# A change to a kernel

A Trainium2 kernel in Tile for eight cores. Each change is traced through the code before it is run; then its result is given, and at the end why.

## The inputs

From the reference program:

~~~python
D_MODEL = 1024
BATCH = 1
SEQ = 1024
DEPTH = 1
PLE_DIM = 256
HG_HEADS = 4
HG_DK = 128
HG_DV = 128
HG_KW = HG_HEADS * HG_DK
HG_VW = HG_HEADS * HG_DV
HG_CHUNK = 64
FOX_HEADS = 8
FOX_DH = 64
FOX_W = FOX_HEADS * FOX_DH
FOX_BLOCK = 128
D_FF = ((-(-8 * D_MODEL // 3) + 255) // 256) * 256
EPS = 1e-6
OFF_HG_Q = 0
OFF_HG_F = OFF_HG_Q + HG_KW
OFF_HG_I = OFF_HG_F + HG_KW
OFF_HG_G = OFF_HG_I + HG_VW
OFF_FOX_Q = OFF_HG_G + HG_VW
OFF_FOX_K = OFF_FOX_Q + FOX_W
OFF_FOX_V = OFF_FOX_K + FOX_W
OFF_FOX_F = OFF_FOX_V + FOX_W
OFF_GATE = OFF_FOX_F + FOX_HEADS
IN_COLS = OFF_GATE + 2 * D_MODEL
kernel_name = "hgrn2_fox_gated_hybrid"
_drawn_inputs = setup_float32
def setup_float32(seed: int = 0) -> dict:
    key = jax.random.key(0)
    ks = jax.random.split(key, 24)
    f32 = jnp.float32
    def w(k, shape, fan_in):
        return jax.random.normal(k, shape, f32) * (fan_in ** -0.5)
    def gain(k, shape):
        return 1.0 + 0.02 * jax.random.normal(k, shape, f32)
    return {
        "x": jax.random.normal(ks[0], (BATCH, SEQ, D_MODEL), f32),
        "p": jax.random.normal(ks[1], (DEPTH, BATCH, SEQ, PLE_DIM), f32),
        "norm_mix_g": gain(ks[2], (DEPTH, D_MODEL)),
        "w_in": w(ks[3], (DEPTH, D_MODEL, IN_COLS), D_MODEL),
        "hg_lb_logits": 0.1 * jax.random.normal(ks[4], (DEPTH + 1, HG_KW), f32),
        "hg_onorm_g": gain(ks[5], (DEPTH, HG_DV)),
        "fox_f_bias": jax.random.uniform(ks[6], (DEPTH, FOX_HEADS), f32, minval=1.0, maxval=4.0),
        "fox_q_norm_g": gain(ks[7], (DEPTH, FOX_DH)),
        "fox_k_norm_g": gain(ks[8], (DEPTH, FOX_DH)),
        "w_branch_a": w(ks[9], (DEPTH, HG_VW, D_MODEL), HG_VW),
        "w_branch_b": w(ks[10], (DEPTH, FOX_W, D_MODEL), FOX_W),
        "w_out": w(ks[11], (DEPTH, D_MODEL, D_MODEL), D_MODEL),
        "norm_ffn_g": gain(ks[12], (DEPTH, D_MODEL)),
        "w_ffn_gate": w(ks[13], (DEPTH, D_MODEL, D_FF), D_MODEL),
        "w_ffn_up": w(ks[14], (DEPTH, D_MODEL, D_FF), D_MODEL),
        "w_ffn_down": w(ks[15], (DEPTH, D_FF, D_MODEL), D_FF),
        "norm_ple_g": gain(ks[16], (DEPTH, D_MODEL)),
        "w_ple_gate": w(ks[17], (DEPTH, D_MODEL, D_MODEL), D_MODEL),
        "w_ple_proj": w(ks[18], (DEPTH, PLE_DIM, D_MODEL), PLE_DIM),
    }
def setup_float32(seed=0):
    import zlib
    import numpy as np
    out = dict(_drawn_inputs(seed))
    spreads = {}
    factors = {'norm_mix_g': 5.052,
     'hg_lb_logits': 8.0,
     'hg_onorm_g': 7.57,
     'fox_q_norm_g': 8.0,
     'fox_k_norm_g': 8.0,
     'norm_ffn_g': 14.751,
     'norm_ple_g': 200.0,
     'w_ple_gate': 22.848,
     'p': 8.0,
     'w_ple_proj': 8.0}
    for name, (base, spread) in spreads.items():
        noise = np.random.default_rng([zlib.crc32(name.encode()), seed]).standard_normal(out[name].shape)
        drawn = base * np.exp(spread * noise) if base else spread * noise
        out[name] = __import__('jax').numpy.asarray(drawn.astype(out[name].dtype))
    for name, factor in factors.items():
        out[name] = (out[name] * factor).astype(out[name].dtype)
    return out
def setup_inputs():
    return {k: jnp.asarray(v).astype(jnp.bfloat16) for k, v in setup_float32(0).items()}
~~~

## The kernel

This version passes the check below.

~~~python
import numpy as np
import ml_dtypes
import concourse.bass as bass
import concourse.tile as tile
from concourse import mybir
from concourse.replica_groups import PhysicalAddress, get_dma_mask_from_physical, logical_to_physical_core_id
BF = mybir.dt.bfloat16
FH = mybir.dt.float16
F32 = mybir.dt.float32
U8 = mybir.dt.uint8
AF = mybir.ActivationFunctionType
ALU = mybir.AluOpType
AX = mybir.AxisListType
EPS = 1e-6
def input_shard_spec():
    return {}
def _tables():
    i = np.arange(128)
    s, t = i[:, None], i[None, :]
    neg = -1e30
    idn = np.eye(128, dtype=np.float32)
    mask_n = np.where(t > s, neg, 0.0)
    mask_t = np.where(t < s, neg, 0.0)
    bfc = np.concatenate([idn, mask_n, mask_t], 1).astype(ml_dtypes.bfloat16)
    fhc = idn.astype(np.float16)
    tri = (s <= t).astype(np.float32)
    f32c = np.concatenate([tri, np.ones((128, 128), np.float32)], 1)
    m8 = (s // 16 == t // 16) & (s % 16 < 8) & (t % 16 >= 8)
    d8 = (s // 8 == t // 8) & (s <= t)
    u8c = np.concatenate([m8, d8], 1).astype(np.uint8)
    half = (np.arange(8) >= 4).astype(np.float32).reshape(1, 8)
    return bfc, fhc, f32c, u8c, half
def kernel(tc, ins, outs):
    nc = tc.nc
    V, S, P, T = nc.vector, nc.scalar, nc.gpsimd, nc.tensor
    pid = nc.partition_id()
    half = pid // 4
    oth = ((pid + 4) % 8) // 4
    head = pid % 4
    out = outs[0]
    D = bass.ds
    x = ins["x"][0]
    w_in = ins["w_in"][0]
    bfc_d, fhc_d, f32c_d, u8c_d, half_d = [nc.inline_tensor(a, name=n) for a, n in zip(_tables(), ["c_bf", "c_fh", "c_f32", "c_u8", "c_half"])]
    from contextlib import ExitStack
    st = ExitStack()
    with st:
        const = st.enter_context(tc.tile_pool(name="const", bufs=1))
        ring = st.enter_context(tc.tile_pool(name="ring", bufs=10))
        ps = st.enter_context(tc.tile_pool(name="ps", bufs=1, space=bass.MemoryType.PSUM))
        mix = ExitStack()
        mx = mix.enter_context(tc.tile_pool(name="mix", bufs=1, side="right"))
        early = ExitStack()
        ea = early.enter_context(tc.tile_pool(name="early", bufs=1))
        def psm():
            return ps.tile([128, 512], F32, name="m", tag="m", bufs=5)
        def pst(dt=FH):
            return ps.tile([128, 8, 128], dt, name="t", tag="t", bufs=2)
        bfc = const.tile([128, 384], BF, name="bfc")
        fhc = const.tile([128, 128], FH, name="fhc")
        f32c = const.tile([128, 256], F32, name="f32c")
        u8c = const.tile([128, 256], U8, name="u8c")
        halfc = const.tile([128, 1], F32, name="halfc")
        gainr = const.tile([26, 128], BF, name="gainr")
        gain = const.tile([128, 26], F32, name="gain")
        xo = const.tile([128, 1024], BF, name="xo")
        po = const.tile([128, 256], BF, name="po")
        fqg = const.tile([128, 64], BF, name="fqg")
        fkg = const.tile([128, 64], BF, name="fkg")
        gg = const.tile([128, 64], F32, name="gg")
        fb = const.tile([128, 1], BF, name="fb")
        ong = const.tile([128, 128], BF, name="ong")
        idb, idh = bfc[:, 0:128], fhc[:, :]
        nhalf = const.tile([128, 8], F32, name="nhalf")
        zc = const.tile([128, 1], F32, name="zc")
        V.memset(nhalf[:], -0.5)
        V.memset(zc[:], 0.0)
        epsc = const.tile([128, 1], F32, name="epsc")
        V.memset(epsc[:], EPS)
        wraw = ea.tile([128, 8, 706], BF, name="wraw")
        wv = w_in.rearrange("(k p) c -> p k c", p=128)
        V.memset(wraw[:, :, 321:322], 0.0)
        xs = [ea.tile([128, 1024], BF, name="xt", tag="xt", bufs=8) for _ in range(8)]
        def load_x(i):
            base = (half if i < 4 else oth) * 512 + (i % 4) * 128
            nc.sync.dma_start(out=xs[i][:], in_=x[D(base, 128), :])
        def load_w(eng, o, src, n):
            eng.dma_start(out=wraw[:, :, o : o + n], in_=wv[:, :, D(src, n)])
        sp = nc.sync
        S.dma_start(out=bfc[:], in_=bfc_d[:, :])
        load_x(0)
        S.dma_start(out=gainr[0:8, :], in_=ins["norm_mix_g"][0].rearrange("(k p) -> k p", p=128))
        S.dma_start(out=gainr[24:26, :], in_=ins["hg_lb_logits"][:, D(head * 128, 128)])
        load_w(sp, 0, 2048 + pid * 64, 64)
        load_w(sp, 64, 2560 + pid * 64, 64)
        load_w(sp, 128, 3072 + pid * 64, 64)
        load_x(1)
        load_w(sp, 192, 1024 + head * 128, 128)
        load_w(sp, 320, 3584 + pid, 1)
        sp.dma_start(out=fqg[:], in_=ins["fox_q_norm_g"][0:1, :].to_broadcast([128, 64]))
        sp.dma_start(out=fkg[:], in_=ins["fox_k_norm_g"][0:1, :].to_broadcast([128, 64]))
        sp.dma_start(out=fb[:], in_=ins["fox_f_bias"][0:1, D(pid, 1)].to_broadcast([128, 1]))
        load_x(2)
        load_w(sp, 322, 1536 + head * 128, 128)
        load_x(3)
        load_w(sp, 578, 512 + head * 128, 128)
        load_x(4)
        for n, k in enumerate(["norm_ffn_g", "norm_ple_g"]):
            sp.dma_start(out=gainr[8 * n + 8 : 8 * n + 16, :], in_=ins[k][0].rearrange("(k p) -> k p", p=128))
        load_w(sp, 450, head * 128, 128)
        load_x(5)
        load_x(6)
        load_x(7)
        sp.dma_start(out=ong[:], in_=ins["hg_onorm_g"][0:1, :].to_broadcast([128, 128]))
        pay_a = const.tile([128, 8, 128], FH, name="pay_a")
        pay_b = const.tile([128, 8, 64], FH, name="pay_b")
        rcv_a = const.tile([128, 8, 128], FH, name="rcv_a")
        rcv_b = const.tile([128, 8, 64], FH, name="rcv_b")
        sga = const.tile([128, 2048], FH, name="sga")
        pp = const.tile([128, 1024], FH, name="pp")
        hg = const.tile([128, 8, 128], FH, name="hg")
        def wtile(pieces, pool=None, after=None):
            t = (pool or ring).tile([128, 8, 512], BF, name="w", tag="w")
            if after is not None:
                P.tensor_copy(t[0:1, 0, 0:1], after)
            for dst, src in pieces(t):
                nc.sync.dma_start(out=dst, in_=src)
            return t
        kp = lambda ap: ap.rearrange("(k p) c -> p k c", p=128)
        def w_gu(n, pool=None, after=None):
            return wtile(lambda t: [(t[:, :, 0:256], kp(ins["w_ffn_gate"][0][:, n * 256 : n * 256 + 256])), (t[:, :, 256:512], kp(ins["w_ffn_up"][0][:, n * 256 : n * 256 + 256]))], pool, after)
        def w_dn(n, pool=None):
            m = 4 if n < 5 else 2
            return wtile(lambda t: [(t[:].rearrange("p (k a) c -> p k (a c)", a=2)[:, 0:m, :], kp(ins["w_ffn_down"][0][n * 512 : n * 512 + m * 128, :]))], pool)
        def w_gate(n):
            return wtile(lambda t: [(t[:], kp(w_in[:, 3592 + n * 512 : 4104 + n * 512]))])
        wgate = [w_gate(0), w_gate(1)]
        sp.dma_start(out=halfc[:], in_=half_d[0:1, D(pid, 1)].to_broadcast([128, 1]))
        sp.dma_start(out=f32c[:], in_=f32c_d[:, :])
        sp.dma_start(out=u8c[:], in_=u8c_d[:, :])
        sp.dma_start(out=po[:], in_=ins["p"][0][0][D(pid * 128, 128), :])
        wgate += [w_gate(2), w_gate(3)]
        wpp = wtile(lambda t: [(t[:].rearrange("p a b -> p (a b)")[:, 0:2048].rearrange("p (k c) -> p k c", k=2), kp(ins["w_ple_proj"][0]))])
        sp.dma_start(out=xo[:], in_=x[D(pid * 128, 128), :])
        wbr = [wtile(lambda t, n=n: [(t[:].rearrange("p (k a) c -> p k (a c)", a=2), kp(ins[n][0]))]) for n in ("w_branch_a", "w_branch_b")]
        wout = [wtile(lambda t, n=n: [(t[:], kp(ins["w_out"][0][:, n * 512 : n * 512 + 512]))]) for n in range(2)]
        wgu, wdn = {}, {}
        wgu[0] = w_gu(0)
        V.tensor_copy(fhc[:], bfc[:, 0:128])
        wsc = mx.tile([128, 8, 706], FH, name="wsc")
        def scale_w(a, b, ks=range(8), act=()):
            for k in ks:
                if k in act:
                    S.activation(wsc[:, k, a:b], wraw[:, k, a:b], AF.Copy, scale=gain[:, k : k + 1])
                else:
                    V.tensor_scalar(wsc[:, k, a:b], wraw[:, k, a:b], gain[:, k : k + 1], None, ALU.mult)
        hT = mx.tile([128, 8, 1024], FH, name="hT")
        qx = mx.tile([128, 8, 64], FH, name="qx")
        kx = mx.tile([128, 8, 64], FH, name="kx")
        vv = mx.tile([128, 8, 192], FH, name="vv")
        vf = mx.tile([128, 8, 65], FH, name="vf")
        gs = mx.tile([128, 4, 128], FH, name="gs")
        lgl = mx.tile([128, 8], F32, name="lgl")
        qT = mx.tile([67, 1024], FH, name="qT")
        kT = mx.tile([67, 1024], FH, name="kT")
        ss = mx.tile([128, 8], F32, name="ss")
        rs = mx.tile([128, 8], F32, name="rs")
        rq = mx.tile([128, 8, 2], F32, name="rq")
        def stat(i):
            S.activation(pp[:], xs[i][:], AF.Square, scale=1.0 / 32, accum_out=ss[:, i : i + 1])
            P.tensor_scalar(rs[:, i : i + 1], ss[:, i : i + 1], EPS, None, ALU.add)
            P.tensor_tensor(out=rs[:, i : i + 1], in0=rs[:, i : i + 1], in1=nhalf[:, 0:1], op=ALU.pow)
        def norm_x(i):
            xn = ea.tile([128, 1024], FH, name="xn", tag="xn", bufs=2)
            V.tensor_scalar(xn[:], xs[i][:], rs[:, i : i + 1], None, ALU.mult)
            return xn
        def norm_t(xn):
            tp = pst()
            for k in range(8):
                T.transpose(tp[:, k, :], xn[:, k * 128 : (k + 1) * 128], idh)
            return tp
        def norm_e(i, tp, evac):
            evac(hT[:, :, i * 128 : (i + 1) * 128], tp[:])
        def proj_mm(i, pa=None, a=0, b=321):
            pa = pa or psm()
            for k in range(8):
                T.matmul(pa[:, a:b], hT[:, k, i * 128 : (i + 1) * 128], wsc[:, k, a:b], start=(k == 0), stop=(k == 7))
            if a == 0:
                V.tensor_scalar(lgl[:, i : i + 1], pa[:, 320:321], fb[:], None, ALU.add)
            return pa
        def proj_sq(i, pa):
            for h in range(2):
                j2 = mx.tile([128, 64], FH, name="j2", tag="j2", bufs=2)
                S.activation(j2[:], pa[:, h * 64 : h * 64 + 64], AF.Square, scale=0.125, accum_out=rq[:, i, h : h + 1])
        def proj_rq(i):
            S.activation(rq[:, i, :], rq[:, i, :], AF.Ln, bias=epsc[:])
            S.activation(rq[:, i, :], rq[:, i, :], AF.Exp, scale=-0.5)
        def proj_v(i, pa):
            S.copy(vv[:, i, :], pa[:, 128:320])
        def proj_qk(i, pa):
            V.scalar_tensor_tensor(qx[:, i, :], pa[:, 0:64], rq[:, i, 0:1], gg[:], ALU.mult, ALU.mult)
            V.tensor_scalar(kx[:, i, :], pa[:, 64:128], rq[:, i, 1:2], None, ALU.mult)
        def proj_rq_pool(i):
            P.tensor_scalar(rq[:, i, :], rq[:, i, :], EPS, None, ALU.add)
            P.tensor_tensor(out=rq[:, i, :], in0=rq[:, i, :], in1=nhalf[:, 0:2], op=ALU.pow)
        def proj_gs_a(i, pa):
            S.activation(gs[:, i, :], pa[:, 322:450], AF.Sigmoid)
        def proj_gs_m(i, pa):
            V.tensor_tensor(out=gs[:, i, :], in0=gs[:, i, :], in1=pa[:, 322:450], op=ALU.mult)
        kx3 = mx.tile([128, 8, 3], FH, name="kx3")
        lg = mx.tile([128, 8], F32, name="lg")
        la = mx.tile([128, 8], F32, name="la")
        le = mx.tile([128, 8], F32, name="le")
        ncs = mx.tile([128, 8], F32, name="ncs")
        P.memset(kx3[:, :, 0:1], 1.0)
        P.memset(le[:, 0:1], 0.0)
        def c_in():
            V.tensor_copy(lg[:, D(half * 4, 4)], lgl[:, 0:4])
            V.tensor_copy(lg[:, D(oth * 4, 4)], lgl[:, 4:8])
            V.tensor_scalar(la[:], lg[:], -1.0, None, ALU.mult)
            V.tensor_tensor(out=la[:], in0=la[:], in1=lg[:], op=ALU.max)
            V.tensor_scalar(lg[:], lg[:], 0.0, None, ALU.min)
        def c_ls():
            S.activation(la[:], la[:], AF.Exp, scale=-1.0)
            S.activation(la[:], la[:], AF.Ln, bias=1.0)
            V.tensor_tensor(out=lg[:], in0=lg[:], in1=la[:], op=ALU.subtract)
            V.tensor_tensor_scan(le[:, 1:8], lg[:, 0:7], zc[:].to_broadcast([128, 7]), 0.0, ALU.add, ALU.add)
        def c_sum():
            pc = psm()
            T.matmul(pc[:, 0:8], f32c[:, 0:128], lg[:], start=True, stop=False)
            T.matmul(pc[:, 0:8], f32c[:, 128:256], le[:], start=False, stop=True)
            V.tensor_scalar(ncs[:], pc[:, 0:8], -1.0, None, ALU.mult)
            V.tensor_copy(kx3[:, :, 1], ncs[:])
            V.tensor_tensor(out=kx3[:, :, 2], in0=ncs[:], in1=kx3[:, :, 1], op=ALU.subtract)
        def fox_t(lh):
            o = half if lh == 0 else oth
            tp = pst()
            for i in range(4):
                T.transpose(tp[0:64, i, :], qx[:, lh * 4 + i, :], idh)
                T.transpose(tp[0:64, 4 + i, :], kx[:, lh * 4 + i, :], idh)
            V.tensor_copy(qT[0:64, D(o * 512, 512)].rearrange("p (i t) -> p i t", i=4), tp[0:64, 0:4, :])
            (S.copy if lh else V.tensor_copy)(kT[0:64, D(o * 512, 512)].rearrange("p (i t) -> p i t", i=4), tp[0:64, 4:8, :])
            P.tensor_copy(vf[:, D(o * 4, 4), 0:64], vv[:, lh * 4 : lh * 4 + 4, 0:64])
        lb = const.tile([128, 2], F32, name="lb")
        ldif = const.tile([128, 1], F32, name="ldif")
        noml = const.tile([128, 1], F32, name="noml")
        Bo = mx.tile([128, 513], F32, name="Bo")
        B2 = mx.tile([128, 513], F32, name="B2")
        ko = mx.tile([128, 512], FH, name="ko")
        ke = mx.tile([128, 512], FH, name="ke")
        sg = mx.tile([128, 512], F32, name="sg")
        sq = mx.tile([128, 512], FH, name="sq")
        qs = mx.tile([128, 512], FH, name="qs")
        qe = mx.tile([128, 512], FH, name="qe")
        qh = sq
        k2 = mx.tile([128, 512], FH, name="k2")
        dec = mx.tile([128, 4], F32, name="dec")
        kn = mx.tile([128, 4, 128], FH, name="kn")
        kn2 = mx.tile([128, 3, 128], FH, name="kn2")
        Ss = [mx.tile([128, 128], F32, name="S%d" % j) for j in range(3)]
        Sb = [mx.tile([128, 128], BF, name="Sb%d" % j) for j in range(4)]
        X = {w: mx.tile([128, 512], FH, name="X%d" % w) for w in (64, 32, 16, 8)}
        qd = mx.tile([128, 512], BF, name="qd")
        kd = mx.tile([128, 512], BF, name="kd")
        zt = mx.tile([128, 128], FH, name="zt")
        V.memset(zt[:], 0.0)
        V.memset(Bo[:, 0:1], 0.0)
        V.memset(vf[:, :, 64:65], 1.0)
        V.memset(qT[64:67, :], 1.0)
        V.memset(qT[64:65, :], 0.0)
        def dtile():
            return mx.tile([128, 512], F32, name="d", tag="d", bufs=5)
        def win(ap, w):
            return ap.rearrange("p (n w) -> p n w", w=w)
        Bt = Bo[:, 1:513]
        def diff(eng, w, first):
            d = dtile()
            eng.tensor_tensor(out=win(d[:], w), in0=win(Bt, w), in1=Bo[:, first:513:w].unsqueeze(2).to_broadcast([128, 512 // w, w]) if first else Bo[:, 0:512:w].unsqueeze(2).to_broadcast([128, 512 // w, w]), op=ALU.subtract)
            return d
        def H_in(a):
            pz = psm()
            for k in range(8):
                T.matmul(pz[:], wsc[:, k, a : a + 128], hT[:, k, 0:512], start=(k == 0), stop=(k == 7))
            return pz
        def H_scan():
            S.preload_act_table_set("natural_log_exp_and_others")
            S.activation(Bo[:, 1:513], sg[:], AF.Ln, scale=lb[:, 1:2], bias=lb[:, 0:1])
            V.tensor_tensor_scan(Bo[:, 1:513], Bo[:, 1:513], zc[:].to_broadcast([128, 512]), 0.0, ALU.add, ALU.add)
        def H_inter_q():
            d = diff(P, 128, 0)
            S.activation(qe[:], d[:], AF.Exp)
        def H_inter_k():
            d = diff(P, 128, 128)
            S.activation(k2[:, 0:384], d[:, 0:384], AF.Exp, scale=-1.0)
            P.tensor_tensor(out=k2[:, 0:384], in0=k2[:, 0:384], in1=ko[:, 0:384], op=ALU.mult)
        def H_kv_a():
            tp = pst()
            for j in range(3):
                T.transpose(tp[:, j, :], k2[:, j * 128 : (j + 1) * 128], idh)
            return tp
        def H_kv_a_ev(tp):
            S.copy(kn2[:], tp[:, 0:3, :])
        def H_kv_b():
            skv = psm()
            for j in range(3):
                T.matmul(skv[:, j * 128 : (j + 1) * 128], kn2[:, j, :], vv[:, j, 64:192], start=True, stop=True)
            V.tensor_copy(Ss[0][:], skv[:, 0:128])
            P.tensor_copy(Sb[1][:], Ss[0][:])
            for j in range(2):
                V.scalar_tensor_tensor(Ss[j + 1][:], Ss[j][:], dec[:, j + 1 : j + 2], skv[:, (j + 1) * 128 : (j + 2) * 128], ALU.mult, ALU.add)
                P.tensor_copy(Sb[j + 2][:], Ss[j + 1][:])
        def H_qh():
            S.activation(qh[:], Bt, AF.Exp)
            P.tensor_tensor(out=qh[:], in0=qh[:], in1=qs[:], op=ALU.mult)
        def H_level(w, eng, mul=V):
            H_level_exp(w, diff(eng, 2 * w, w), mul)
        def H_level_exp(w, d, mul):
            e3 = win(X[w][:], 2 * w)
            S.activation(e3[:, :, 0:w], win(d[:], 2 * w)[:, :, 0:w], AF.Exp, scale=-1.0)
            S.activation(e3[:, :, w : 2 * w], win(d[:], 2 * w)[:, :, w : 2 * w], AF.Exp)
            mul.tensor_tensor(out=e3[:, :, 0:w], in0=e3[:, :, 0:w], in1=win(ko[:], 2 * w)[:, :, 0:w], op=ALU.mult)
            mul.tensor_tensor(out=e3[:, :, w : 2 * w], in0=e3[:, :, w : 2 * w], in1=win(qs[:], 2 * w)[:, :, w : 2 * w], op=ALU.mult)
        def H_diag_exp(d):
            S.activation(qd[:], d[:], AF.Exp)
            S.activation(kd[:], d[:], AF.Exp, scale=-1.0)
            P.tensor_tensor(out=qd[:], in0=qd[:], in1=qs[:], op=ALU.mult)
            P.tensor_tensor(out=kd[:], in0=kd[:], in1=ko[:], op=ALU.mult)
        def gate_mm(n, k0, k1, pz=None):
            if pz is None:
                pz = ps.tile([128, 512], F32, name="g", tag="g", bufs=1)
            for k in range(k0, k1):
                T.matmul(pz[:], hg[:, k, :], wgate[n][:, k, :], start=(k == 0), stop=(k == 7))
            return pz
        def gate(n):
            pz = gate_mm(n, 0, 8)
            S.copy(sga[:, n * 512 : n * 512 + 512], pz[:])
        poT = const.tile([128, 2, 128], BF, name="poT")
        def p_proj_a():
            tp = pst(BF)
            for k in range(2):
                T.transpose(tp[:, k, :], po[:, k * 128 : k * 128 + 128], idb)
            S.copy(poT[:], tp[:, 0:2, :])
        def p_proj_b(n):
            wppv = wpp[:].rearrange("p a b -> p (a b)")
            pz = psm()
            for k in range(2):
                T.matmul(pz[:], poT[:, k, :], wppv[:, k * 1024 + n * 512 : k * 1024 + n * 512 + 512], start=(k == 0), stop=(k == 1))
            S.activation(pp[:, n * 512 : n * 512 + 512], pz[:], AF.Copy, scale=0.5)
        ET = mybir.EngineType
        order = tc.manual_schedule(engines={ET.PE, ET.DVE, ET.Activation})
        order.__enter__()
        S.preload_act_table_set("sigmoid_and_others")
        gps = pst(BF)
        T.transpose(gps[:, 0, 0:8], gainr[0:8, :], bfc[0:8, 0:8])
        V.tensor_copy(gain[:, 0:8], gps[:, 0, 0:8])
        stat(0)
        tp = norm_t(norm_x(0))
        scale_w(0, 192)
        norm_e(0, tp, V.tensor_copy)
        stat(1)
        scale_w(192, 322, act=range(4, 8))
        tp = norm_t(norm_x(1))
        norm_e(1, tp, S.copy)
        V.tensor_tensor(out=gg[:], in0=fqg[:], in1=fkg[:], op=ALU.mult)
        V.tensor_scalar(gg[:], gg[:], 0.125, None, ALU.mult)
        pa0 = proj_mm(0)
        stat(2)
        scale_w(322, 450)
        pa1 = proj_mm(1)
        proj_sq(0, pa0)
        proj_rq_pool(0)
        proj_v(0, pa0)
        proj_mm(0, pa0, 322, 450)
        proj_mm(1, pa1, 322, 450)
        tp = norm_t(norm_x(2))
        proj_sq(1, pa1)
        proj_rq_pool(1)
        stat(3)
        norm_e(2, tp, V.tensor_copy)
        proj_gs_a(0, pa0)
        proj_qk(0, pa0)
        proj_v(1, pa1)
        proj_gs_a(1, pa1)
        proj_gs_m(0, pa0)
        proj_qk(1, pa1)
        pa2 = proj_mm(2, b=450)
        xn3 = norm_x(3)
        proj_gs_m(1, pa1)
        proj_sq(2, pa2)
        proj_rq_pool(2)
        tp = norm_t(xn3)
        norm_e(3, tp, S.copy)
        proj_v(2, pa2)
        proj_gs_a(2, pa2)
        stat(4)
        scale_w(578, 706)
        proj_qk(2, pa2)
        proj_gs_m(2, pa2)
        pa3 = proj_mm(3, b=450)
        proj_sq(3, pa3)
        proj_rq_pool(3)
        xn4 = norm_x(4)
        proj_v(3, pa3)
        proj_gs_a(3, pa3)
        pzf = H_in(578)
        scale_w(450, 578)
        proj_qk(3, pa3)
        proj_gs_m(3, pa3)
        tp = norm_t(xn4)
        norm_e(4, tp, V.tensor_copy)
        gps = pst(BF)
        T.transpose(gps[:, 0, 0:26], gainr[:], bfc[0:26, 0:26])
        V.tensor_copy(gain[:, 8:26], gps[:, 0, 8:26])
        V.tensor_tensor(out=ldif[:], in0=gain[:, 24:25], in1=gain[:, 25:26], op=ALU.subtract)
        S.activation(lb[:, 0:1], ldif[:], AF.Sigmoid)
        S.activation(lb[:, 1:2], ldif[:], AF.Sigmoid, scale=-1.0)
        V.tensor_scalar(noml[:], lb[:, 1:2], -1.0, None, ALU.mult)
        S.activation(sg[:], pzf[:], AF.Sigmoid)
        stat(5)
        pzq = H_in(450)
        xn5 = norm_x(5)
        V.tensor_scalar(ko[:], sg[:], noml[:], lb[:, 1:2], ALU.mult, ALU.add)
        S.activation(sq[:], pzq[:], AF.Sigmoid)
        H_scan()
        V.tensor_tensor(out=qs[:], in0=sq[:], in1=pzq[:], op=ALU.mult)
        P.tensor_tensor(out=gs[:], in0=gs[:], in1=ong[:].unsqueeze(1).to_broadcast([128, 4, 128]), op=ALU.mult)
        fox_t(0)
        pa = proj_mm(4)
        tp = norm_t(xn5)
        norm_e(5, tp, V.tensor_copy)
        stat(6)
        proj_sq(4, pa)
        proj_rq(4)
        proj_v(4, pa)
        proj_qk(4, pa)
        V.tensor_tensor(out=hg[:], in0=hT[:, :, D(head * 128, 128)], in1=gain[:, 0:8].unsqueeze(2).to_broadcast([128, 8, 128]), op=ALU.mult)
        stat(7)
        tp = norm_t(norm_x(6))
        norm_e(6, tp, S.copy)
        gate(0)
        tp = norm_t(norm_x(7))
        norm_e(7, tp, V.tensor_copy)
        H_inter_q()
        pa = proj_mm(5)
        d32 = diff(V, 64, 32)
        proj_sq(5, pa)
        proj_rq(5)
        proj_v(5, pa)
        pa6 = proj_mm(6)
        proj_qk(5, pa)
        proj_sq(6, pa6)
        proj_rq(6)
        proj_v(6, pa6)
        V.tensor_tensor(out=qe[:], in0=qe[:], in1=qs[:], op=ALU.mult)
        proj_qk(6, pa6)
        H_inter_k()
        d64 = diff(P, 128, 64)
        pa = proj_mm(7)
        c_in()
        proj_sq(7, pa)
        c_ls()
        proj_rq(7)
        proj_v(7, pa)
        proj_qk(7, pa)
        V.tensor_tensor(out=dec[:], in0=Bo[:, 128:513:128], in1=Bo[:, 0:512:128], op=ALU.subtract)
        S.activation(dec[:], dec[:], AF.Exp)
        H_level_exp(64, d64, P)
        d16 = diff(P, 32, 16)
        early.close()
        ringb = st.enter_context(tc.tile_pool(name="ringb", bufs=3, reuse_waits="tile"))
        lt = mix.enter_context(tc.tile_pool(name="late", bufs=1, side="right", reuse_waits="tile"))
        wgu[1] = w_gu(1)
        wdn[0] = w_dn(0)
        wgu[2] = w_gu(2, ringb)
        wgu[3] = w_gu(3, ringb)
        wdn[1] = w_dn(1, ringb)
        sc = lt.tile([128, 512], FH, name="sc")
        def H_scores_a():
            pA = ps.tile([128, 512], F32, name="g", tag="g", bufs=1)
            T.matmul(pA[:], zt[:], qs[:], start=True, stop=False, skip_group_check=True)
            for j in range(4):
                for w in (64, 32, 16):
                    for i in range(64 // w):
                        a = 2 * w * i
                        kk = j * 128 + a
                        T.matmul(pA[a : a + w, kk + w : kk + 2 * w], X[w][:, kk : kk + w], X[w][:, kk + w : kk + 2 * w], start=False, stop=True, skip_group_check=True)
            S.copy(sc[:], pA[:])
        def H_scores_d(l, r):
            pX = psm()
            for j in range(4):
                c = slice(j * 128, (j + 1) * 128)
                T.matmul(pX[:, c], l[:, c], r[:, c], start=True, stop=True)
            return pX
        def H_merge(k, pX):
            v4 = lambda ap: ap.rearrange("p (j t) -> p j t", j=4)
            V.copy_predicated(v4(sc[:]), u8c[:, 128 * k : 128 * k + 128].unsqueeze(1).to_broadcast([128, 4, 128]), v4(pX[:]))
        ya = k2
        def H_out_mm():
            po_ = ps.tile([128, 512], F32, name="g", tag="g", bufs=1)
            for j in range(4):
                c = slice(j * 128, (j + 1) * 128)
                T.matmul(po_[:, c], sc[:, c], vv[:, j, 64:192], start=True, stop=False)
                if j:
                    T.matmul(po_[:, c], qe[:, c], Sb[j][:], start=False, stop=False)
                T.matmul(po_[:, c], qh[:, c], Sb[0][:], start=False, stop=True)
            return po_
        def H_out_sq(po_):
            sso = lt.tile([128, 4], F32, name="sso")
            for j in range(4):
                junk = lt.tile([128, 128], FH, name="junk", tag="junk", bufs=2)
                S.activation(junk[:, 0:128], po_[:, j * 128 : (j + 1) * 128], AF.Square, scale=128 ** -0.5, accum_out=sso[:, j : j + 1])
            S.activation(sso[:], sso[:], AF.Ln, bias=epsc[:])
            S.activation(sso[:], sso[:], AF.Exp, scale=-0.5)
            return sso
        def H_fin(po_, sso):
            tp = pst()
            for j in range(4):
                c = slice(j * 128, (j + 1) * 128)
                V.scalar_tensor_tensor(ya[:, c], po_[:, c], sso[:, j : j + 1], gs[:, j, :], ALU.mult, ALU.mult)
                T.transpose(tp[:, j, :], ya[:, j * 128 : (j + 1) * 128], idh)
            V.tensor_copy(pay_a[:, D(half * 4, 4), :], tp[:, 0:4, :])
        mm = lt.tile([128, 8, 2], F32, name="mm")
        nm = lt.tile([128, 8], FH, name="nm")
        def F_max(i, b):
            n = (i + 1) * 128
            c0, c1 = b * 512, min(n, b * 512 + 512)
            last = c1 == n
            sp_ = psm()
            T.matmul(sp_[:, 0 : c1 - c0], qT[:, i * 128 : n], kT[:, c0:c1], start=True, stop=not last)
            if last:
                T.matmul(sp_[:, c1 - c0 - 128 : c1 - c0], idb, bfc[:, 128:256], start=False, stop=True)
            V.reduce_max(mm[:, i, b : b + 1], sp_[:, 0 : c1 - c0], AX.X)
        def F_neg(h):
            s4 = slice(h * 4, h * 4 + 4)
            if h:
                V.tensor_tensor(out=mm[:, s4, 0], in0=mm[:, s4, 0], in1=mm[:, s4, 1], op=ALU.max)
            V.tensor_scalar(nm[:, s4], mm[:, s4, 0], -1.0, None, ALU.mult)
        def F_mrow(h):
            tp = pst()
            for i in range(4):
                T.transpose(tp[64:65, i, :], nm[:, h * 4 + i : h * 4 + i + 1], idh)
            V.tensor_copy(qT[64:65, h * 512 : h * 512 + 512].rearrange("p (i t) -> p i t", i=4), tp[64:65, 0:4, :])
        pT = [lt.tile([128, 1024 - 128 * j], FH, name="pT%d" % j) for j in range(8)]
        def F_exp(h, j):
            t0, t1 = max(j * 128, h * 512), h * 512 + 512
            sp_ = psm()
            dg = t0 == j * 128
            T.matmul(sp_[:, 0 : t1 - t0], kT[:, j * 128 : j * 128 + 128], qT[:, t0:t1], start=True, stop=not dg)
            if dg:
                T.matmul(sp_[:, 0:128], idb, bfc[:, 256:384], start=False, stop=True)
            S.activation(pT[j][:, t0 - j * 128 : t1 - j * 128], sp_[:, 0 : t1 - t0], AF.Exp)
        def F_pv(i):
            ov = psm()
            for j in range(i + 1):
                T.matmul(ov[:, 0:65], pT[j][:, (i - j) * 128 : (i - j + 1) * 128], vf[:, j, :], start=(j == 0), stop=(j == i))
            rd = lt.tile([128, 1], F32, name="rd", tag="rd", bufs=3)
            V.reciprocal(rd[:], ov[:, 64:65])
            V.tensor_scalar(pay_b[:, i, :], ov[:, 0:64], rd[:], None, ALU.mult)
        xch = tc.collective(replica_groups=[list(range(8))], shared_outs=[rcv_a[:], rcv_b[:]], sems=2)
        cc = xch.__enter__()
        P.memset(pay_a[:], 0.0)
        e2 = sg
        e2b = lt.tile([128, 512], FH, name="e2b")
        pf = psm()
        for k in range(8):
            T.matmul(pf[:], wsc[:, k, 578:706], hT[:, k, 512:1024], start=(k == 0), stop=(k == 7))
        S.activation(e2[:], pf[:], AF.Abs)
        c_sum()
        fox_t(1)
        tp = pst()
        for i in range(8):
            T.transpose(tp[64:67, i, :], kx3[:, i, :], idh)
        V.tensor_copy(kT[64:67, 0:512].rearrange("p (i t) -> p i t", i=4), tp[64:67, 0:4])
        S.copy(kT[64:67, 512:1024].rearrange("p (i t) -> p i t", i=4), tp[64:67, 4:8])
        S.activation(e2[:], e2[:], AF.Exp, scale=-1.0)
        dd = diff(P, 8, 4)
        d8 = diff(P, 16, 8)
        S.activation(e2[:], e2[:], AF.Ln, bias=1.0)
        for i in range(4):
            F_max(i, 0)
        H_kv_a_mm = H_kv_a()
        pz1 = gate_mm(1, 0, 2)
        H_kv_a_ev(H_kv_a_mm)
        H_level_exp(32, d32, P)
        H_level_exp(16, d16, P)
        F_neg(0)
        V.scalar_tensor_tensor(e2[:], pf[:], 0.0, e2[:], ALU.min, ALU.subtract)
        F_max(4, 0)
        gate_mm(1, 2, 4, pz1)
        F_mrow(0)
        F_max(4, 1)
        F_max(5, 0)
        gate_mm(1, 4, 8, pz1)
        S.activation(e2[:], e2[:], AF.Exp)
        S.activation(B2[:, 0:512], e2[:], AF.Ln, scale=lb[:, 1:2], bias=lb[:, 0:1])
        S.copy(sga[:, 512:1024], pz1[:])
        V.tensor_scalar(dd[:], dd[:], 80.0, -80.0, ALU.min, ALU.max)
        H_level_exp(8, d8, P)
        P.tensor_scalar(ke[:], e2[:], noml[:], lb[:, 1:2], ALU.mult, ALU.add)
        V.tensor_tensor_scan(B2[:, 0:512], B2[:, 0:512], zc[:].to_broadcast([128, 512]), 0.0, ALU.add, ALU.add)
        F_max(5, 1)
        pz2 = ps.tile([128, 512], F32, name="t2", tag="t", bufs=2)
        gate_mm(2, 0, 3, pz2)
        F_max(6, 0)
        H_diag_exp(dd)
        gate_mm(2, 3, 5, pz2)
        F_max(6, 1)
        H_scores_a()
        S.activation(e2b[:], B2[:, 0:512], AF.Exp, scale=-1.0, bias=B2[:, 511:512])
        P.tensor_tensor(out=ke[:], in0=ke[:], in1=e2b[:], op=ALU.mult)
        F_max(7, 0)
        gate_mm(2, 5, 8, pz2)
        F_max(7, 1)
        S.copy(sga[:, 1024:1536], pz2[:])
        for j in range(4):
            F_exp(0, j)
        S.activation(qh[:], Bt, AF.Exp)
        P.tensor_tensor(out=qh[:], in0=qh[:], in1=qs[:], op=ALU.mult)
        F_neg(1)
        F_mrow(1)
        pB = H_scores_d(X[8], X[8])
        pC = H_scores_d(kd, qd)
        H_merge(0, pB)
        H_merge(1, pC)
        F_exp(1, 0)
        F_exp(1, 1)
        tp = pst()
        for j in range(4):
            T.transpose(tp[:, j, :], ke[:, j * 128 : (j + 1) * 128], idh)
        V.tensor_copy(kn[:], tp[:, 0:4, :])
        F_exp(1, 2)
        F_exp(1, 3)
        sp = psm()
        for j in range(4):
            T.matmul(sp[:, 0:128], kn[:, j, :], vv[:, 4 + j, 64:192], start=(j == 0), stop=(j == 3))
        V.tensor_scalar(Sb[0][:], sp[:, 0:128], halfc[:], None, ALU.mult)
        H_kv_b()
        for j in range(4, 8):
            F_exp(1, j)
        po_ = H_out_mm()
        sso = H_out_sq(po_)
        for i in range(4):
            F_pv(i)
        H_fin(po_, sso)
        cc.remote_dma_broadcast_einops(rcv_a[:], pay_a[:], remote_sem=cc.sems[0], rearrange="R p S f -> S p R f")
        for i in range(4, 8):
            F_pv(i)
        cc.remote_dma_broadcast_einops(rcv_b[:], pay_b[:], remote_sem=cc.sems[1], rearrange="R p S f -> S p R f")
        p_proj_a()
        pz3 = gate_mm(3, 0, 8, psm())
        tc.keep_in_program_order(S.preload_act_table_set("silu_and_others"))
        S.activation(sga[:, 0:1536], sga[:, 0:1536], AF.Tanh, scale=0.5)
        S.activation(sga[:, 1536:2048], pz3[:], AF.Tanh, scale=0.5)
        cc.wait_inc(cc.sems[0], 16, acquire=[rcv_a[:]])
        cc.wait_inc(cc.sems[1], 16, acquire=[rcv_b[:]])
        xch.__exit__(None, None, None)
        mix.close()
        dn = st.enter_context(tc.tile_pool(name="dense", bufs=1, side="right", reuse_waits="tile"))
        ring2 = st.enter_context(tc.tile_pool(name="ring2", bufs=4, side="right", reuse_waits="tile"))
        wgu[4] = w_gu(4, None, rcv_b[0:1, 0, 0:1])
        wgu[5] = w_gu(5)
        wdn[2] = w_dn(2)
        wgu[6] = w_gu(6, ring2)
        wgu[7] = w_gu(7, ring2)
        wdn[3] = w_dn(3, ring2)
        wgu[8] = w_gu(8, ring2)
        wgu[9] = w_gu(9)
        wdn[4] = w_dn(4)
        wgu[10] = w_gu(10)
        wdn[5] = w_dn(5)
        wple = [wtile(lambda t, n=n: [(t[:], kp(ins["w_ple_gate"][0][:, n * 512 : n * 512 + 512]))]) for n in range(2)]
        yT = dn.tile([128, 8, 128], FH, name="yT")
        def get_a():
            V.tensor_copy(yT[:, 0:4, :], rcv_a[:, D(half * 4, 4), :])
        def get_b():
            tp = pst()
            for a in range(4):
                T.transpose(tp[:, a, :], rcv_b[:, 2 * a : 2 * a + 2, :].rearrange("p h d -> p (h d)"), idh)
            S.copy(yT[:, 4:8, :], tp[:, 0:4, :])
        mg = dn.tile([128, 1024], FH, name="mg")
        mt = [dn.tile([128, 512], FH, name="mt%d" % n) for n in range(4)]
        def branch(b, n):
            wb = wbr[b][:].rearrange("p (k a) c -> p k (a c)", a=2)
            pu = psm()
            for k in range(4):
                T.matmul(pu[:], yT[:, 4 * b + k, :], wb[:, k, n * 512 : n * 512 + 512], start=(k == 0), stop=(k == 3))
            return pu
        def gated(b, n, pu):
            o = b * 1024 + n * 512
            V.scalar_tensor_tensor(mt[2 * b + n][:], sga[:, o : o + 512], 1.0, pu[:], ALU.add, ALU.mult)
        get_a()
        pua = [branch(0, 0), branch(0, 1)]
        get_b()
        p_proj_b(0)
        p_proj_b(1)
        for n in range(2):
            gated(0, n, pua[n])
        pub = [branch(1, 0), branch(1, 1)]
        for n in range(2):
            gated(1, n, pub[n])
            V.tensor_tensor(out=mg[:, n * 512 : n * 512 + 512], in0=mt[n][:], in1=mt[2 + n][:], op=ALU.add)
        mgT = dn.tile([128, 8, 128], FH, name="mgT")
        def flip(src, hh):
            tp = pst()
            for k in range(4):
                T.transpose(tp[:, k, :], src[:, (hh * 4 + k) * 128 : (hh * 4 + k + 1) * 128], idh)
            return tp
        pz1 = [psm(), psm()]
        def w_out_mm(kh, n):
            for k in range(kh * 4, kh * 4 + 4):
                T.matmul(pz1[n][:], mgT[:, k, :], wout[n][:, k, :], start=(k == 0), stop=(k == 7))
        tp = flip(mg, 0)
        S.copy(mgT[:, 0:4, :], tp[:, 0:4, :])
        w_out_mm(0, 0)
        tp = flip(mg, 1)
        V.tensor_copy(mgT[:, 4:8, :], tp[:, 0:4, :])
        w_out_mm(0, 1)
        x1 = dn.tile([128, 1024], FH, name="x1")
        hfT = dn.tile([128, 8, 128], BF, name="hfT")
        for n in range(2):
            c = slice(n * 512, n * 512 + 512)
            w_out_mm(1, n)
            V.scalar_tensor_tensor(x1[:, c], pz1[n][:], 0.5, xo[:, c], ALU.mult, ALU.add)
        tp = flip(x1, 0)
        for k in range(4):
            S.activation(hfT[:, k, :], tp[:, k, :], AF.Copy, scale=gain[:, 8 + k : 9 + k])
        order.__exit__(None, None, None)
        tp = flip(x1, 1)
        V.tensor_tensor(out=hfT[:, 4:8, :], in0=tp[:, 0:4, :], in1=gain[:, 12:16].unsqueeze(2).to_broadcast([128, 4, 128]), op=ALU.mult)
        def rstd_of(xf, name, f=1.0, parts=2):
            s_ = dn.tile([128, 2], F32, name=name)
            r_ = dn.tile([128, 1], F32, name=name + "r")
            j_ = dn.tile([128, 1024], FH, name="junk2", tag="junk2", bufs=1)
            w = 1024 // parts
            for n in range(parts):
                S.activation(j_[:, n * w : n * w + w], xf[:, n * w : n * w + w], AF.Square, scale=f / 32, accum_out=s_[:, n : n + 1])
            if parts == 2:
                P.tensor_scalar(r_[:], s_[:, 0:1], s_[:, 1:2], EPS * f * f, ALU.add, ALU.add)
            else:
                P.tensor_scalar(r_[:], s_[:, 0:1], EPS * f * f, None, ALU.add)
            P.tensor_tensor(out=r_[:], in0=r_[:], in1=nhalf[:, 0:1], op=ALU.pow)
            return r_
        r1 = rstd_of(x1, "r1", parts=1)
        hid = dn.tile([128, 2816], BF, name="hid")
        hidT = dn.tile([128, 22, 128], BF, name="hidT")
        pd = [psm(), psm()]
        def down(m, cols=(0, 1)):
            wv_ = wdn[m][:].rearrange("p (k a) c -> p k (a c)", a=2)
            for k in range(m * 4, min(22, m * 4 + 4)):
                for n in cols:
                    T.matmul(pd[n][:], hidT[:, k, :], wv_[:, k % 4, n * 512 : n * 512 + 512], start=(k == 0), stop=(k == 21))
        def hid_t(n):
            tp = pst(BF)
            for q in range(2):
                T.transpose(tp[:, q, :], hid[:, n * 256 + q * 128 : n * 256 + q * 128 + 128], idb)
            V.tensor_copy(hidT[:, 2 * n : 2 * n + 2, :], tp[:, 0:2, :])
        for n in range(11):
            pz = psm()
            for k in range(8):
                T.matmul(pz[:], hfT[:, k, :], wgu[n][:, k, :], start=(k == 0), stop=(k == 7))
            sl = dn.tile([128, 256], F32, name="sl", tag="sl", bufs=3)
            S.activation(sl[:], pz[:, 0:256], AF.Silu, scale=r1[:])
            V.scalar_tensor_tensor(hid[:, n * 256 : n * 256 + 256], pz[:, 256:512], r1[:], sl[:], ALU.mult, ALU.mult)
            if n:
                hid_t(n - 1)
            if n in (3, 5, 7):
                down((n - 3) // 2)
            if n in (8, 9):
                for m in range(8 * (n - 8), 8 * (n - 8) + 8):
                    wt, k = wple[m // 8], m % 8
                    V.tensor_scalar(wt[:].bitcast(FH)[:, k, :], wt[:, k, :], gain[:, 16 + k : 17 + k], None, ALU.mult)
        hid_t(10)
        x2 = dn.tile([128, 1024], FH, name="x2")
        hpT = dn.tile([128, 8, 128], FH, name="hpT")
        def x2_half(n):
            c = slice(n * 512, n * 512 + 512)
            V.tensor_tensor(out=x2[:, c], in0=pd[n][:], in1=x1[:, c], op=ALU.add)
        def hp_half(n, ev):
            tp = pst()
            for k in range(4):
                T.transpose(tp[:, k, :], x2[:, (n * 4 + k) * 128 : (n * 4 + k + 1) * 128], idh)
            ev(hpT[:, 4 * n : 4 * n + 4, :], tp[:, 0:4, :])
        pq = {}
        def ple_mm(n, k0, k1):
            if k0 == 0:
                pq[n] = psm()
            for k in range(k0, k1):
                T.matmul(pq[n][:, 0:256], hpT[:, k, :], wple[n // 2][:].bitcast(FH)[:, k, (n % 2) * 256 : (n % 2) * 256 + 256], start=(k == 0), stop=(k == 7))
        order = tc.manual_schedule(engines={ET.PE, ET.DVE, ET.Activation})
        order.__enter__()
        down(3, (0,))
        down(4, (0,))
        down(5, (0,))
        x2_half(0)
        down(3, (1,))
        s2 = dn.tile([128, 2], F32, name="s2")
        r2 = dn.tile([128, 1], F32, name="r2")
        j2_ = dn.tile([128, 1024], FH, name="junk3")
        def sq2(n):
            c = slice(n * 512, n * 512 + 512)
            S.activation(j2_[:, c], x2[:, c], AF.Square, scale=1.0 / 16, accum_out=s2[:, n : n + 1])
        sq2(0)
        down(4, (1,))
        hp_half(0, S.copy)
        down(5, (1,))
        x2_half(1)
        sq2(1)
        P.tensor_scalar(r2[:], s2[:, 0:1], s2[:, 1:2], EPS * 4, ALU.add, ALU.add)
        P.tensor_tensor(out=r2[:], in0=r2[:], in1=nhalf[:, 0:1], op=ALU.pow)
        ple_mm(0, 0, 4)
        hp_half(1, V.tensor_copy)
        ple_mm(1, 0, 4)
        def eight(mask):
            out_mask = 0
            while out_mask.bit_count() < 8:
                out_mask |= mask & -mask
                mask &= mask - 1
            return out_mask
        oo = dn.tile([128, 1024], BF, name="oo")
        og = [ring.tile([128, 8, 512], BF, name="w", tag="w") for n in range(2)]
        ogq = [og[n // 2][:, :, (n % 2) * 256 : (n % 2) * 256 + 256] for n in range(4)]
        with tc.collective(replica_groups=[list(range(8))], shared_outs=[og[0][:], og[1][:]], sems=4) as cc:
            for n in range(4):
                c = slice(n * 256, n * 256 + 256)
                ple_mm(n, 4 if n < 2 else 0, 8)
                pz = pq[n]
                sl = dn.tile([128, 256], FH, name="sl2", tag="sl2", bufs=4)
                S.activation(sl[:], pz[:, 0:256], AF.Tanh, scale=r2[:])
                V.scalar_tensor_tensor(sl[:], sl[:], 1.0, pp[:, c], ALU.add, ALU.mult)
                V.tensor_tensor(out=oo[:, c], in0=sl[:], in1=x2[:, c], op=ALU.add)
            order.__exit__(None, None, None)
            for arm in tc.SwitchCoreId([mybir.EngineType.Pool]):
                rank = arm.logical % 8
                to = PhysicalAddress.from_phys(logical_to_physical_core_id(arm.logical - rank, arm.node_id_4), node_id=arm.node_id_4)
                mask = eight(get_dma_mask_from_physical(arm.pa.phys, to.phys))
                if rank == 0:
                    cc.wait_entry_barrier(synchronizes=[])
                for n in range(4):
                    if rank:
                        cc.remote_dma(ogq[n][:, rank, :], oo[:, n * 256 : n * 256 + 256], remote_sem=cc.sems[n], pid=to.pnc, routing_id=to.rid, dma_engine_mask=mask)
                    else:
                        cc.wait_inc(cc.sems[n], 56, acquire=[ogq[n]])
        ov = out[0].rearrange("(r p) f -> p r f", p=128)
        with tc.If(pid == 0):
            for n in range(4):
                eng = nc.sync if n % 2 == 0 else S
                c = slice(n * 256, n * 256 + 256)
                if n % 2:
                    c2 = slice(n * 256 - 256, n * 256 + 256)
                    eng.dma_start(out=ov[:, 0, c2], in_=oo[:, c2])
                eng.dma_start(out=ov[:, 1:8, c], in_=ogq[n][:, 1:8, :])
~~~

## The check

Each version is built for the chip and then run in the instruction-level simulator with its race detector on. The run must end, and the outputs must be finite and agree with the reference within bounds. A version can fail by a data race, a semaphore race, a deadlock, NaN or inf, wrong values, a read of memory that it has not written, or a refusal by the build. The simulator fills memory that was never written with NaN and refuses most reads of bytes that still belong to an earlier tile. Tile gives a tile its slot at its first write; tiles of one tag take their slots in the order in which the code first writes them, while other ready work may be reordered; a deadlock over slots is found when the kernel is built.

## Change 1, to the kernel above

~~~diff
--- before.py
+++ after.py
@@ -171,7 +171,7 @@
             P.tensor_scalar(rs[:, i : i + 1], ss[:, i : i + 1], EPS, None, ALU.add)
             P.tensor_tensor(out=rs[:, i : i + 1], in0=rs[:, i : i + 1], in1=nhalf[:, 0:1], op=ALU.pow)
         def norm_x(i):
-            xn = ea.tile([128, 1024], FH, name="xn", tag="xn", bufs=2)
+            xn = ea.tile([128, 1024], FH, name="xn", tag="xn", bufs=3)
             V.tensor_scalar(xn[:], xs[i][:], rs[:, i : i + 1], None, ALU.mult)
             return xn
         def norm_t(xn):
@@ -185,8 +185,6 @@
             pa = pa or psm()
             for k in range(8):
                 T.matmul(pa[:, a:b], hT[:, k, i * 128 : (i + 1) * 128], wsc[:, k, a:b], start=(k == 0), stop=(k == 7))
-            if a == 0:
-                V.tensor_scalar(lgl[:, i : i + 1], pa[:, 320:321], fb[:], None, ALU.add)
             return pa
         def proj_sq(i, pa):
             for h in range(2):
@@ -198,6 +196,7 @@
         def proj_v(i, pa):
             S.copy(vv[:, i, :], pa[:, 128:320])
         def proj_qk(i, pa):
+            V.tensor_scalar(lgl[:, i : i + 1], pa[:, 320:321], fb[:], None, ALU.add)
             V.scalar_tensor_tensor(qx[:, i, :], pa[:, 0:64], rq[:, i, 0:1], gg[:], ALU.mult, ALU.mult)
             V.tensor_scalar(kx[:, i, :], pa[:, 64:128], rq[:, i, 1:2], None, ALU.mult)
         def proj_rq_pool(i):
@@ -347,7 +346,7 @@
                 T.matmul(pz[:], poT[:, k, :], wppv[:, k * 1024 + n * 512 : k * 1024 + n * 512 + 512], start=(k == 0), stop=(k == 1))
             S.activation(pp[:, n * 512 : n * 512 + 512], pz[:], AF.Copy, scale=0.5)
         ET = mybir.EngineType
-        order = tc.manual_schedule(engines={ET.PE, ET.DVE, ET.Activation})
+        order = tc.manual_schedule(engines={ET.PE, ET.DVE, ET.Activation, ET.Pool})
         order.__enter__()
         S.preload_act_table_set("sigmoid_and_others")
         gps = pst(BF)
@@ -360,54 +359,58 @@
         stat(1)
         scale_w(192, 322, act=range(4, 8))
         tp = norm_t(norm_x(1))
-        norm_e(1, tp, S.copy)
+        norm_e(1, tp, V.tensor_copy)
         V.tensor_tensor(out=gg[:], in0=fqg[:], in1=fkg[:], op=ALU.mult)
         V.tensor_scalar(gg[:], gg[:], 0.125, None, ALU.mult)
         pa0 = proj_mm(0)
         stat(2)
         scale_w(322, 450)
+        xn2 = norm_x(2)
         pa1 = proj_mm(1)
         proj_sq(0, pa0)
         proj_rq_pool(0)
         proj_v(0, pa0)
+        tp = norm_t(xn2)
         proj_mm(0, pa0, 322, 450)
         proj_mm(1, pa1, 322, 450)
-        tp = norm_t(norm_x(2))
+        stat(3)
+        norm_e(2, tp, V.tensor_copy)
+        proj_qk(0, pa0)
         proj_sq(1, pa1)
         proj_rq_pool(1)
-        stat(3)
-        norm_e(2, tp, V.tensor_copy)
+        proj_v(1, pa1)
         proj_gs_a(0, pa0)
-        proj_qk(0, pa0)
-        proj_v(1, pa1)
         proj_gs_a(1, pa1)
+        pa2 = proj_mm(2, b=450)
+        xn3 = norm_x(3)
         proj_gs_m(0, pa0)
         proj_qk(1, pa1)
-        pa2 = proj_mm(2, b=450)
-        xn3 = norm_x(3)
         proj_gs_m(1, pa1)
+        tp = norm_t(xn3)
+        norm_e(3, tp, S.copy)
+        scale_w(578, 706, act=range(4, 8))
         proj_sq(2, pa2)
         proj_rq_pool(2)
-        tp = norm_t(xn3)
-        norm_e(3, tp, S.copy)
         proj_v(2, pa2)
         proj_gs_a(2, pa2)
         stat(4)
-        scale_w(578, 706)
+        pa3 = proj_mm(3, b=450)
         proj_qk(2, pa2)
         proj_gs_m(2, pa2)
-        pa3 = proj_mm(3, b=450)
+        xn4 = norm_x(4)
+        tp = norm_t(xn4)
+        norm_e(4, tp, V.tensor_copy)
+        stat(5)
+        pzf = H_in(578)
+        scale_w(450, 578)
         proj_sq(3, pa3)
         proj_rq_pool(3)
-        xn4 = norm_x(4)
         proj_v(3, pa3)
         proj_gs_a(3, pa3)
-        pzf = H_in(578)
-        scale_w(450, 578)
+        stat(6)
         proj_qk(3, pa3)
         proj_gs_m(3, pa3)
-        tp = norm_t(xn4)
-        norm_e(4, tp, V.tensor_copy)
+        xn5 = norm_x(5)
         gps = pst(BF)
         T.transpose(gps[:, 0, 0:26], gainr[:], bfc[0:26, 0:26])
         V.tensor_copy(gain[:, 8:26], gps[:, 0, 8:26])
@@ -416,30 +419,29 @@
         S.activation(lb[:, 1:2], ldif[:], AF.Sigmoid, scale=-1.0)
         V.tensor_scalar(noml[:], lb[:, 1:2], -1.0, None, ALU.mult)
         S.activation(sg[:], pzf[:], AF.Sigmoid)
-        stat(5)
+        tp = norm_t(xn5)
+        norm_e(5, tp, S.copy)
         pzq = H_in(450)
-        xn5 = norm_x(5)
+        xn6 = norm_x(6)
+        stat(7)
         V.tensor_scalar(ko[:], sg[:], noml[:], lb[:, 1:2], ALU.mult, ALU.add)
+        P.tensor_tensor(out=gs[:], in0=gs[:], in1=ong[:].unsqueeze(1).to_broadcast([128, 4, 128]), op=ALU.mult)
+        fox_t(0)
         S.activation(sq[:], pzq[:], AF.Sigmoid)
+        pa = proj_mm(4)
         H_scan()
         V.tensor_tensor(out=qs[:], in0=sq[:], in1=pzq[:], op=ALU.mult)
-        P.tensor_tensor(out=gs[:], in0=gs[:], in1=ong[:].unsqueeze(1).to_broadcast([128, 4, 128]), op=ALU.mult)
-        fox_t(0)
-        pa = proj_mm(4)
-        tp = norm_t(xn5)
-        norm_e(5, tp, V.tensor_copy)
-        stat(6)
+        tp = norm_t(xn6)
+        norm_e(6, tp, V.tensor_copy)
+        V.tensor_tensor(out=hg[:], in0=hT[:, :, D(head * 128, 128)], in1=gain[:, 0:8].unsqueeze(2).to_broadcast([128, 8, 128]), op=ALU.mult)
+        xn7 = norm_x(7)
         proj_sq(4, pa)
         proj_rq(4)
         proj_v(4, pa)
         proj_qk(4, pa)
-        V.tensor_tensor(out=hg[:], in0=hT[:, :, D(head * 128, 128)], in1=gain[:, 0:8].unsqueeze(2).to_broadcast([128, 8, 128]), op=ALU.mult)
-        stat(7)
-        tp = norm_t(norm_x(6))
-        norm_e(6, tp, S.copy)
+        tp = norm_t(xn7)
+        norm_e(7, tp, V.tensor_copy)
         gate(0)
-        tp = norm_t(norm_x(7))
-        norm_e(7, tp, V.tensor_copy)
         H_inter_q()
         pa = proj_mm(5)
         d32 = diff(V, 64, 32)
~~~

### Trace

1. The hunks, in order.
 - `xn` goes from `bufs=2` to `bufs=3`: 2048 bytes per partition more in pool `early`.
 - `proj_mm` loses the write of `lgl[:, i : i + 1]` from PSUM column 320.
 - `proj_qk` gains that same write as its first line.
 - The first `manual_schedule` now also orders `ET.Pool`.
 - The opening sequence for tiles 0 to 7 is reordered: `stat`, `norm_x`, `norm_t`, `norm_e`, `proj_*`, `scale_w`, `H_in`, `fox_t(0)`, `gate(0)`. Some evacuations switch between `S.copy` and `V.tensor_copy`, and `scale_w(578, 706)` gives chunks 4 to 7 to the Scalar engine. The tags touched include `t`, `m` and `xn`.

2. Space for the third `xn` slot, in bytes per partition with 32-byte padding. `const` adds up to 21120 and `ring` to 10 × 8192 = 81920. `early` is 11296 + 16384 + 3 × 2048 = 33824. `mix` is 72960, of which `wsc` and `hT` take 27680 and tag `d` takes 10240. The sum is 209824. The Trainium skill (SBUF page) gives about 208 KiB usable, so about 3,000 remain. After `early.close()` the left side holds `ringb`, 24576, and the right side `late`, about 12000; neither grew. That later peak, near 212576, is also in the passing code, which agrees with the limit. The space closes.

3. Can the `xn` ring stall? In the new order `xn2` is made after tiles 0 and 1 were transposed, and each later `xn` is transposed before two more are created. With three slots no allocation waits on a transpose that stands later. Closed.

4. Are the statistics ready for each `norm_x`? `stat(2)` precedes `xn2 = norm_x(2)`, `stat(3)` precedes `xn3`, and `stat(4)` precedes `xn4`. `stat(5)` stands before `pzf`, ahead of `xn5`; `stat(6)` precedes `xn6`; `stat(7)` precedes `xn7`. Every `rs` column has its writer first.

5. PSUM tag `m`, five slots. First writes come in the order pa0, pa1, pa2, pa3, pzf, pzq, pa of tile 4, and so on. `pzq` is the sixth and needs the slot of pa0, whose last reader `proj_gs_m(0, pa0)` stands well before `pzq = H_in(450)`. Tile 4 takes the slot of pa1, last read by `proj_gs_m(1, pa1)`, also earlier. Tile 5 takes pa2, finished likewise. No wait on a later line.

6. PSUM tag `t`, two slots. `norm_t(xn2)` follows the evacuation of tile 1, and `norm_e(2, ...)` stands before `norm_t(xn3)`. The second `gps` follows `norm_e(4, ...)`, and `tp` of tile 5 is evacuated before `fox_t(0)` allocates. At most two are open at any point. Closed.

7. Does Pool in the fixed order produce a cycle? Each Pool line reads what earlier lines write: `rs` after the Square in `stat`, `rq` after `proj_sq`, `gs` after `proj_gs_m(3, pa3)`, and `vf` from `vv` after `proj_v(3, pa3)`. Later, `P.tensor_copy(t[0:1, 0, 0:1], after)` for `wgu[4]` reads `rcv_b` after its `wait_inc`; its ring slot depends on gate matmuls in earlier lines. All these edges point backwards in the text, so ordering the Pool queue adds no cycle among the printed lines.

8. Operands of the engine swaps. `V.tensor_copy` and `S.copy` from PSUM to `hT` are legal for both engines, and `scale_w` on the Scalar engine uses `AF.Copy` with a per-partition `gain`. `H_in(578)` follows both `scale_w(578, 706, ...)` and `norm_e(3, tp, S.copy)`; `pzq` follows `scale_w(450, 578)`. `hg` reads `hT` columns `head*128`, at most 511, written by tiles 0 to 3. These hold.

9. The moved `lgl` write. Who writes each column, and before which read? The readers are in `c_in`: `V.tensor_copy(lg[:, D(half * 4, 4)], lgl[:, 0:4])` and `V.tensor_copy(lg[:, D(oth * 4, 4)], lgl[:, 4:8])`. Before the change column i was written inside `proj_mm(i)`. Now it is written in `proj_qk(i, pa)`.
 - Trip 0: `proj_qk(0, pa0)` writes column 0 long before `c_in`.
 - Trip 4: `proj_qk(4, pa)` is before `proj_mm(5)`.
 - Trips 5 and 6: `proj_qk(5, pa)` and `proj_qk(6, pa6)` both stand before `H_inter_k()`.
 - Trip 7: the tail, untouched by the diff, reads `pa = proj_mm(7)`, `c_in()`, `proj_sq(7, pa)`, `c_ls()`, `proj_rq(7)`, `proj_v(7, pa)`, `proj_qk(7, pa)`.
 Column 7 is therefore written four helper calls after `c_in()` has read it.

10. Could the schedule put the write ahead? Both are Vector instructions, and Vector is under `manual_schedule`, so `c_in` issues first. Tile's dependencies follow trace order as well: the read followed by the write becomes a WAR edge, which holds the write behind the read. Could an initial value exist? `lgl` is allocated once from `mix` with `bufs=1`; no memset names it, and the only writer is the moved line. Column 7 has no earlier bytes.

11. The effect: `lgl[:, 7]` holds the fill for unwritten memory, NaN, when the copy reads it. If the read were let through, it would pass to `lg`, where one column of the `oth` half would be bad, then through `c_ls` and `c_sum` into `ncs`, `kx3` and `kT`. Even with any finite value there, the last forget-gate column would be wrong. It happens on every core.

12. Weighing. Space, rings, statistics and Pool order all close. One fault is certain on every schedule: `c_in` reads `lgl[:, 7:8]` before its only write, which has moved to `proj_qk(7, pa)`. The forecast is a failure by a read of never-written memory; NaN is the alternative label for it.

Verdict before the run: it reads memory that it has not written, or goes out of bounds (chance of passing: 3 in 100).

### Result

The version read memory that it had not written, or went out of bounds.

~~~text
concourse.bass_interp.WorkerFailure: Worker process crashed during simulation: 1 (exit code 1), 2 (exit code 1), 3 (exit code 1), 4 (exit code 1), 5 (exit code 1), 6 (exit code 1), 7 (exit code 1), 8 (exit code 1)
Worker 1 raised RuntimeError: Attempt to read data for sbuf tensor lgl_212 (id: 56) accessed memory that's partially uninitialized
(The other workers' errors are in this exception's `raised`, and on stderr.)
~~~

## Trying a fix

Step 9 already found it: `lgl_212` is "partially uninitialized" because the `c_in` copy of `lgl[:, 4:8]` finds only column 7 unwritten, and all eight workers run it. The repair must put `proj_qk(7, pa)` before `c_in()`, with `c_ls()` after both; the moved write stays.

~~~diff
--- before.py
+++ after.py
@@ -459,10 +459,10 @@
         d64 = diff(P, 128, 64)
         pa = proj_mm(7)
-        c_in()
         proj_sq(7, pa)
-        c_ls()
         proj_rq(7)
         proj_v(7, pa)
         proj_qk(7, pa)
+        c_in()
+        c_ls()
         V.tensor_tensor(out=dec[:], in0=Bo[:, 128:513:128], in1=Bo[:, 0:512:128], op=ALU.subtract)
         S.activation(dec[:], dec[:], AF.Exp)
~~~

All eight columns of `lgl` are now written before `c_in` reads them, and `lg`, `la` and `le` are first needed in `c_sum`, further on. No tile, slot or byte is added, and `proj_sq`, `proj_rq`, `proj_v` and `proj_qk` touch none of those tiles except through `lgl`. The remaining risk is a fault that the early crash hid, above all from the fixed Pool order; the traced edges all point backwards, so a pass is expected. Chance of passing: 90 in 100.

The patched version passed the check.

The pass confirms the new order in the simulator, with no further fault that the check sees; the patched version was not run on a chip. It cures the read but adds more order than needed. "The repair must put `proj_qk(7, pa)` before `c_in()`" is too strong: only the column 7 write must come first. The overlap of `c_in` and `c_ls` with tile 7's statistics goes. Nor does `c_sum` read `la`; `c_ls` does.

## Why change 1 failed

The rule comes from the code and the message: a write that follows its reader in program order cannot feed it, since Tile takes the pair as a read before a write. In the passing kernel `proj_mm(7)` itself wrote column 7 before `c_in()`. A chip would be harmed too (not run): whatever bytes lie there become the forget-gate logits of one 128-token block, and go through `lg` and `ncs` into `kT`.

The trace in hindsight. Step 9 decided it, by running the trips up to 7; step 10 closed the ways out. The distance in step 9 is loosely counted: `proj_qk(7, pa)` is the fifth helper call after `c_in()`, with four calls between them. Step 2 holds in its sum: with 21120, 81920, 33824 and 72960 the total is 209824, so about 3,000 bytes remain of about 208 KiB. The first run settled the space, slot and Pool-order doubts as far as building goes. The patched version, with the third `xn` slot and Pool in the fixed order, then ran to the end and passed, so these hid no second fault that the check sees. In step 11, "the last forget-gate column" is right only for cores with `half` equal to 0. For cores with `half` equal to 1 the bad column is block 3 of `lg`, and the scan into `le` carries it on into the later blocks, which step 11 leaves out.

To carry over. When a write moves from one helper into another that is called later, follow every call of the helper, the last one in unchanged lines included, and check that each column is written before the first read that spans it.
